# A change to a kernel

A Trainium2 kernel in Tile. Each change is traced through the code before it is run; then its result is given, and at the end why.

## The inputs

From the reference program:

~~~python
D_MODEL = 1024
BATCH = 1
SEQ = 512
DEPTH = 2
CTX_LEN = 256
GRID_W = 64
FOURIER_WIDTH = D_MODEL // 4
N_FOURIER_HEADS = 4
FOURIER_HEAD_DIM = FOURIER_WIDTH // N_FOURIER_HEADS
V_HEAD_DIM = 64
QK_NOPE_DIM = 64
QK_ROPE_DIM = 32
QK_HEAD_DIM = QK_NOPE_DIM + QK_ROPE_DIM
N_MLA_HEADS = (D_MODEL - FOURIER_WIDTH) // V_HEAD_DIM
MLA_WIDTH = N_MLA_HEADS * V_HEAD_DIM
Q_LORA_RANK = 384
KV_LORA_RANK = 128
MIX_WIDTH = FOURIER_WIDTH + MLA_WIDTH
IN_PROJ_WIDTH = FOURIER_WIDTH + Q_LORA_RANK + KV_LORA_RANK + QK_ROPE_DIM
D_FF = 2816
CONV_WIDTH = 3
ROPE_THETA = 10000.0
NORM_EPS = 1e-6
Q_BLOCK = 128
SOFTMAX_SCALE = QK_HEAD_DIM ** -0.5
N_MOD = 6
kernel_name = "hybrid_fourier_mla_convffn_dit"
_drawn_inputs = setup_inputs
def setup_inputs(seed: int = 0) -> dict:
    key = jax.random.key(seed)
    ks = jax.random.split(key, 24)
    f32 = jnp.float32
    def nrm(k, shape, scale):
        return jax.random.normal(k, shape, f32) * scale
    def gain(k, shape):
        return 1.0 + 0.02 * jax.random.normal(k, shape, f32)
    L, D = DEPTH, D_MODEL
    return {
        "x": jax.random.normal(ks[0], (BATCH, SEQ, D), f32),
        "c": jax.random.normal(ks[1], (BATCH, D), f32),
        "ctx": jax.random.normal(ks[2], (BATCH, CTX_LEN, D), f32),
        "c_ctx": jax.random.normal(ks[3], (D,), f32),
        "w_ada": nrm(ks[4], (L, D, N_MOD * D), 0.5 * D ** -0.5),
        "b_ada": nrm(ks[5], (L, N_MOD * D), 0.02),
        "g_mix": gain(ks[6], (L, D)),
        "w_in": nrm(ks[7], (L, D, IN_PROJ_WIDTH), D ** -0.5),
        "w_fourier": nrm(ks[8], (L, FOURIER_WIDTH, FOURIER_WIDTH), FOURIER_WIDTH ** -0.5),
        "b_fourier": nrm(ks[9], (L, FOURIER_WIDTH), 0.02),
        "g_q_a": gain(ks[10], (L, Q_LORA_RANK)),
        "w_q_b": nrm(ks[11], (L, Q_LORA_RANK, N_MLA_HEADS * QK_HEAD_DIM), Q_LORA_RANK ** -0.5),
        "g_kv_a": gain(ks[12], (L, KV_LORA_RANK)),
        "w_kv_b": nrm(ks[13], (L, KV_LORA_RANK, N_MLA_HEADS * (QK_NOPE_DIM + V_HEAD_DIM)), KV_LORA_RANK ** -0.5),
        "w_out": nrm(ks[14], (L, MIX_WIDTH, D), MIX_WIDTH ** -0.5),
        "g_ffn": gain(ks[15], (L, D)),
        "w_up": nrm(ks[16], (L, D, 2 * D_FF), D ** -0.5),
        "w_dw": nrm(ks[17], (L, CONV_WIDTH, 2 * D_FF), CONV_WIDTH ** -0.5),
        "b_dw": nrm(ks[18], (L, 2 * D_FF), 0.02),
        "w_down": nrm(ks[19], (L, D_FF, D), D_FF ** -0.5),
        "g_final": gain(ks[20], (D,)),
    }
def setup_inputs(seed=0):
    import zlib
    import numpy as np
    out = dict(_drawn_inputs(seed))
    spreads = {}
    factors = {'ctx': 4.223,
     'g_mix': 8.0,
     'b_fourier': 8.0,
     'g_q_a': 8.0,
     'g_kv_a': 8.0,
     'g_ffn': 6.201,
     'b_dw': 6.966,
     'g_final': 2.95}
    for name, (base, spread) in spreads.items():
        noise = np.random.default_rng([zlib.crc32(name.encode()), seed]).standard_normal(out[name].shape)
        drawn = base * np.exp(spread * noise) if base else spread * noise
        out[name] = __import__('jax').numpy.asarray(drawn.astype(out[name].dtype))
    for name, factor in factors.items():
        out[name] = (out[name] * factor).astype(out[name].dtype)
    return out
~~~

## The kernel

This version passes the check below.

~~~python
from contextlib import ExitStack
import numpy as np
import concourse.bass as bass
from concourse import mybir
from concourse.masks import make_identity
F32 = mybir.dt.float32
F32R = mybir.dt.float32r
AF = mybir.ActivationFunctionType
ALU = mybir.AluOpType
AX = mybir.AxisListType
DRAM = bass.MemoryType.DRAM
PSUM = bass.MemoryType.PSUM
P = 128
D = 1024
KD = D // P
NL, NC, NT = 512, 256, 768
DEPTH = 2
GRID_W = 64
FW = 256
HD = 64
ROPE = 32
QK = 96
NH = 12
NPAIR = NH // 2
QR = 384
D_FF = 2816
NFF = D_FF // P
EPS = 1e-6
SM_SCALE = float(QK ** -0.5)
THETA = 10000.0
LAT = (0, NL)
CTX = (NL, NT)
FULL = (0, NT)
V_BADA, V_GMIX, V_GFFN, V_GQ, V_GKV, V_BF = 0, 48, 56, 64, 67, 68
NVEC = 70
V_DW, V_BDW, NDW = 0, 132, 176
NF = 258
NFC = 130
def f(ap):
    return ap.bitcast(F32)
def bc(ap, n):
    return ap.unsqueeze(len(ap.shape)).to_broadcast(list(ap.shape) + [n])
class Emit:
    def __init__(self, ctx, tc, A):
        self.tc, self.nc, self.A = tc, tc.nc, A
        nc = self.nc
        e = ctx.enter_context
        self.cp = e(tc.tile_pool(name="cp", bufs=1))
        self.sb = e(tc.tile_pool(name="sb", bufs=1))
        self.ps = e(tc.tile_pool(name="ps", bufs=1, space=PSUM))
        self.dr = e(tc.tile_pool(name="dr", bufs=1, space=DRAM))
        self.uid = 0
    NB = 2
    def nm(self, s):
        self.uid += 1
        return f"{s}_{self.uid}"
    SLOTS = {"H": 16, "x": 8, "q": 8, "k": 8, "v": 6, "p": 9, "qs": 2, "wr": 3, "wh": 4, "wl": 4}
    def t(self, tag, dt=F32, shape=None):
        return self.sb.tile(shape or [P, NT], dt, name=self.nm(tag), tag=tag, bufs=self.SLOTS[tag])
    def big(self):
        return self.ps.tile([P, 1024], F32, name=self.nm("big"), tag="big", bufs=2)
    def sm(self):
        return self.ps.tile([P, 512], F32, name=self.nm("sm"), tag="sm", bufs=4)
    def weight(self, src, nk, m=P, heng="act", leng="dve", tags=("wh", "wl")):
        nc = self.nc
        raw = self.t("wr", F32, [P, nk, m])
        nc.sync.dma_start(out=raw, in_=src)
        step = max(1, 512 // m)
        parts = []
        for i, k0 in enumerate(range(0, nk, step)):
            k1 = min(nk, k0 + step)
            wh = self.t(tags[0], F32R, [P, k1 - k0, m])
            wl = self.t(tags[1], F32R, [P, k1 - k0, m])
            pick = lambda e: e if isinstance(e, str) else e[i % len(e)]
            self.split(wh, wl, raw[:, k0:k1, :], pick(heng), pick(leng))
            parts.append((wh, wl))
        return [(parts[k // step][0][:, k % step, :], parts[k // step][1][:, k % step, :]) for k in range(nk)]
    def split(self, h, l, x, heng="act", leng="dve"):
        nc = self.nc
        if heng == "act":
            nc.scalar.copy(out=h, in_=x)
        elif heng == "dve":
            nc.vector.tensor_copy(out=h, in_=x)
        else:
            nc.gpsimd.tensor_scalar(out=h, in0=x, scalar1=1.0, scalar2=1.0, op0=ALU.mult, op1=ALU.mult)
        eng = nc.vector if leng == "dve" else nc.gpsimd
        eng.tensor_tensor(out=l, in0=x, in1=f(h), op=ALU.subtract)
    def mm3(self, out, w, x, start, stop):
        mm = self.nc.tensor.matmul
        (wh, wl), (xh, xl) = w, x
        mm(out, wh, xh, start=start, stop=False)
        mm(out, wh, xl, start=False, stop=False)
        mm(out, wl, xh, start=False, stop=stop)
    def consts(self):
        nc, A = self.nc, self.A
        cp = self.cp
        self.cc = cp.tile([P, KD, 2], F32, name="cc")
        nc.sync.dma_start(out=self.cc, in_=A["c2"])
        self.sc = cp.tile([P, KD, 32], F32, name="sc")
        nc.vector.memset(self.sc, 0.0)
        nc.scalar.activation(out=self.sc[:, :, 0:2], in_=self.cc, func=AF.Silu)
        self.vec = []
        self.mod = []
        self.A1 = []
        self.A2 = []
        self.gq = []
        for l in range(DEPTH):
            self.vec.append(cp.tile([P, NVEC], F32, name=f"vec{l}"))
            self.mod.append(cp.tile([P, 48, 2], F32, name=f"mod{l}"))
            self.A1.append(cp.tile([P, KD, 2], F32, name=f"a1_{l}"))
            self.A2.append(cp.tile([P, KD, 2], F32, name=f"a2_{l}"))
            self.gq.append(cp.tile([P, 3], F32, name=f"gq{l}"))
        nc.sync.dma_start(out=self.vec[0], in_=A["vec"][0])
        self.ident = cp.tile([P, P], F32, name="ident")
        make_identity(nc, self.ident)
        self.ones = cp.tile([P, P], F32, name="ones")
        nc.vector.memset(self.ones, 1.0)
    def late_consts(self):
        nc, A, cp = self.nc, self.A, self.cp
        self.rope = cp.tile([P, 2, NL], F32, name="rope")
        nc.sync.dma_start(out=self.rope, in_=A["rope"])
        nc.sync.dma_start(out=self.vec[1], in_=A["vec"][1])
        self.gfin = cp.tile([P, KD], F32, name="gfin")
        nc.sync.dma_start(out=self.gfin, in_=A["g_final"])
        for l in range(DEPTH):
            nc.vector.tensor_scalar(out=self.gq[l], in0=self.vec[l][:, V_GQ:V_GQ + 3], scalar1=SM_SCALE, scalar2=None, op0=ALU.mult)
    def ada(self, l, ch, tags):
        nc = self.nc
        ws = []
        for k in range(KD):
            w = self.t(tags[k % len(tags)], F32, [P, 512])
            nc.sync.dma_start(out=w, in_=self.A["w_ada"][l, ch, k])
            ws.append(w)
        def run():
            acc = self.sm()
            for k in range(KD):
                g = k % 4
                nc.tensor.matmul(acc[32 * g:32 * g + 32, :], self.sc[:, k, :], ws[k], start=k < 4, stop=k >= 4)
            r = self.t(tags[0], F32, [P, 512])
            nc.scalar.copy(out=r, in_=acc)
            return lambda: fin(r)
        def fin(r):
            tp = self.sm()
            for q in range(4):
                nc.tensor.transpose(out=tp[:, q * P:(q + 1) * P], in_=r[:, q * P:(q + 1) * P], identity=self.ident)
            c0 = 4 * ch
            m = self.mod[l][:, c0:c0 + 4, :]
            view = tp.rearrange("p (q j s) -> p q s j", q=4, j=4)[:, :, 0:2, :]
            nc.vector.tensor_reduce(out=m, in_=view, axis=AX.X, op=ALU.add)
            nc.vector.tensor_tensor(out=m, in0=m, in1=bc(self.vec[l][:, V_BADA + c0:V_BADA + c0 + 4], 2), op=ALU.add)
            if ch in (2, 3, 8, 9):
                a, v = (self.A1[l], V_GMIX) if ch < 4 else (self.A2[l], V_GFFN)
                o = 4 * (ch % 2)
                nc.vector.scalar_tensor_tensor(out=a[:, o:o + 4, :], in0=m, scalar=1.0, in1=bc(self.vec[l][:, v + o:v + o + 4], 2), op0=ALU.add, op1=ALU.mult)
        return run
    def ada_rows(self):
        nc, A = self.nc, self.A
        cut = NT
        tiles = [(0, c) for c in range(40, 48)] + [(1, c) for c in range(48)]
        groups = [tiles[i:i + 3] for i in range(0, len(tiles), 3)]
        hold = {}
        def start():
            c0, c1, rest = (self.t("p") for _ in range(3))
            for s, c in enumerate((c0, c1)):
                nc.sync.dma_start(out=c, in_=A["c_row"][s:s + 1, :cut].to_broadcast([P, cut]))
                nc.sync.dma_start(out=rest[:, 256 * s:256 * s + 256], in_=A["c_row"][s:s + 1, cut:].to_broadcast([P, D - cut]))
            for c in (c0, c1, rest[:, :512]):
                nc.scalar.activation(out=c[:, :], in_=c[:, :], func=AF.Silu)
            hold["c"] = [(c0, rest[:, 0:256]), (c1, rest[:, 256:512])]
        def load(gi):
            n = len(groups[gi])
            ws = [self.t("p") for _ in range(n)]
            tail = self.t("p", F32, [P, 3, D - cut])
            nc.sync.dma_start(out=tail[:, :n, :], in_=A["w_ada_t"][gi, :, :n, cut:])
            for j in range(n):
                nc.sync.dma_start(out=ws[j], in_=A["w_ada_t"][gi, :, j, :cut])
            hold["w"] = [(ws[j], tail[:, j, :]) for j in range(n)]
        def dots(gi):
            n = len(groups[gi])
            part = self.sb.tile([P, 2, 3, 2], F32, name=self.nm("part"), tag="part", bufs=2)
            ws = hold.pop("w")
            junk = self.t("p")
            for j in range(n):
                for s in range(2):
                    for q in range(2):
                        w = ws[j][q]
                        nc.vector.scalar_tensor_tensor(out=junk[:, :w.shape[-1]], in0=w, scalar=1.0, in1=hold["c"][s][q], op0=ALU.mult, op1=ALU.mult, accum_out=part[:, q, j, s:s + 1])
            i = 0
            while i < n:
                l, c = groups[gi][i]
                m = len([g for g in groups[gi][i:] if g[0] == l])
                mod = self.mod[l][:, c:c + m, :]
                nc.vector.tensor_tensor(out=mod, in0=part[:, 0, i:i + m, :], in1=part[:, 1, i:i + m, :], op=ALU.add)
                nc.vector.tensor_tensor(out=mod, in0=mod, in1=bc(self.vec[l][:, V_BADA + c:V_BADA + c + m], 2), op=ALU.add)
                i += m
        def job(i):
            if i == 0:
                start()
            if i > 0:
                dots(i - 1)
            if i < len(groups):
                load(i)
            else:
                for a, c, v in ((self.A1[1], 8, V_GMIX), (self.A2[1], 32, V_GFFN)):
                    nc.vector.scalar_tensor_tensor(out=a, in0=self.mod[1][:, c:c + KD, :], scalar=1.0, in1=bc(self.vec[1][:, v:v + KD], 2), op0=ALU.add, op1=ALU.mult)
        return [lambda i=i: job(i) for i in range(len(groups) + 1)]
    def stat_begin(self, cnt):
        return {"acc": None, "n": 0, "cnt": cnt}
    def sq_add(self, st, xk):
        nc = self.nc
        sq = self.t("p")[:, :xk.shape[-1]]
        nc.scalar.activation(out=sq, in_=xk, func=AF.Square)
        eps = EPS * st["cnt"] / P
        if st["n"] == 0:
            st["acc"] = sq
        elif st["n"] == 1:
            nc.vector.scalar_tensor_tensor(out=sq, in0=st["acc"], scalar=eps, in1=sq, op0=ALU.add, op1=ALU.add)
            st["acc"] = sq
        else:
            nc.vector.tensor_tensor(out=st["acc"], in0=st["acc"], in1=sq, op=ALU.add)
        st["n"] += 1
    def stat_end(self, st):
        nc = self.nc
        acc, cnt = st["acc"], st["cnt"]
        n = acc.shape[-1]
        if st["n"] == 1:
            nc.vector.tensor_scalar(out=acc, in0=acc, scalar1=EPS * cnt / P, scalar2=None, op0=ALU.add)
        s = self.sm()[:, :n]
        nc.tensor.matmul(s, self.ones, acc, start=True, stop=True)
        y = self.t("p")[:, :n]
        u = self.t("p")[:, :n]
        nc.scalar.activation(out=y, in_=s, func=AF.Ln, scale=1.0 / cnt)
        nc.scalar.activation(out=y, in_=y, func=AF.Exp, scale=-0.5)
        nc.scalar.activation(out=u, in_=y, func=AF.Square)
        nc.vector.scalar_tensor_tensor(out=u, in0=s, scalar=-0.5 / cnt, in1=u, op0=ALU.mult, op1=ALU.mult)
        nc.vector.scalar_tensor_tensor(out=y, in0=u, scalar=1.5, in1=y, op0=ALU.add, op1=ALU.mult)
        return y
    def norm_apply(self, x, rstd, seg, a, b, s, H):
        nc = self.nc
        lo, hi = seg
        n = hi - lo
        for k in range(KD):
            v = self.t("qs")[:, :n]
            nc.vector.scalar_tensor_tensor(out=v, in0=x[k][:, lo:hi], scalar=a[:, k, s:s + 1], in1=rstd, op0=ALU.mult, op1=ALU.mult)
            h, l = H[k]
            nc.scalar.activation(out=h[:, lo:hi], in_=v, func=AF.Identity, bias=b[:, k, s:s + 1])
            nc.vector.scalar_tensor_tensor(out=l[:, lo:hi], in0=v, scalar=b[:, k, s:s + 1], in1=f(h)[:, lo:hi], op0=ALU.add, op1=ALU.subtract)
    def affine(self, x, k0, k1, s, seg, H):
        nc = self.nc
        lo, hi = seg
        for k in range(k0, k1):
            h, l = H[k]
            a, b = self.A1[0][:, k, s:s + 1], self.mod[0][:, k, s:s + 1]
            xk = x[k][:, lo:hi]
            nc.scalar.activation(out=h[:, lo:hi], in_=xk, func=AF.Identity, scale=a, bias=b)
            eng = nc.vector if k % 2 == 0 else nc.gpsimd
            eng.tensor_scalar(out=xk, in0=xk, scalar1=a, scalar2=b, op0=ALU.mult, op1=ALU.add)
            nc.vector.tensor_tensor(out=l[:, lo:hi], in0=xk, in1=f(h)[:, lo:hi], op=ALU.subtract)
    def norm_x(self, x, seg):
        lo, hi = seg
        st = self.stat_begin(D)
        for k in range(KD):
            self.sq_add(st, x[k][:, lo:hi])
        return self.stat_end(st)
    def hl(self, tag):
        return self.t(tag, F32R), self.t(tag, F32R)
    def xs(self, p, lo, hi):
        return p[0][:, lo:hi], p[1][:, lo:hi]
    def w_in(self, l, H, pre, fillers):
        nc, A = self.nc, self.A
        idx = {"kv": 0, "q0": 1, "q1": 2, "q2": 3, "f0": 4, "f1": 5}
        groups = [("kv", "q0"), ("q1",), ("q2",), ("f0",), ("f1",), ("kr",)] if l == 0 else [("q0", "q1"), ("q2",), ("kv",), ("kr",), ("f0",), ("f1",)]
        lat_only = lambda n: l == 1 and n[0] in "qf"
        raws, U, out = {}, [], {}
        for gi, names in enumerate(groups):
            accs, ws = {}, {}
            for n in names:
                segs = [LAT] if lat_only(n) else [LAT, CTX]
                if n not in ("q1", "f0") or len(names) == 2:
                    b = self.big()
                    accs[n] = [(b[:, lo:hi], lo, hi) for lo, hi in segs], [(b[:, :segs[-1][1]], 0, segs[-1][1])]
                else:
                    pc = [(self.sm()[:, :hi - lo], lo, hi) for lo, hi in segs]
                    accs[n] = pc, pc
                ws[n] = pre.get(n) or (self.weight(A["w_in"][l, idx[n]], KD, heng="pool") if n in idx else self.w_rope(l))
            for k in range(KD):
                for n in names:
                    for acc, lo, hi in accs[n][0]:
                        self.mm3(acc, ws[n][k], self.xs(H[k], lo, hi), k == 0, k == KD - 1)
            for n in names:
                if n[0] == "f":
                    h, lw = self.hl("v")
                    for a, lo, hi in accs[n][1]:
                        nc.scalar.copy(out=h[:, lo:hi], in_=a)
                        nc.vector.tensor_tensor(out=lw[:, lo:hi], in0=a, in1=f(h)[:, lo:hi], op=ALU.subtract)
                    U.append((h, lw))
                else:
                    r = raws[n] = self.t("p")
                    for a, lo, hi in accs[n][1]:
                        nc.scalar.copy(out=r[:, lo:hi], in_=a)
            if "kv" in names:
                out["ckv"] = self.lowrank_norm([raws["kv"]], self.vec[l][:, V_GKV:V_GKV + 1], P, [LAT, CTX])[0]
            if fillers:
                fillers.pop(0)()
            if "q2" in names:
                out["cq"] = self.lowrank_norm([raws["q0"], raws["q1"], raws["q2"]], self.gq[l], QR, [LAT] if l == 1 else [LAT, CTX])
            if names[0] == "q2":
                out["cs"] = self.dft_c()
                out["tabs"] = self.dft_tabs(0, "q", "k")
        out["U"], out["kr"] = U, raws["kr"]
        return out
    def w_rope(self, l):
        nc = self.nc
        raw = self.t("wr", F32, [P, KD, 1, ROPE])
        nc.sync.dma_start(out=raw, in_=self.A["w_rope"][l].unsqueeze(2))
        parts = []
        for k0 in (0, 4):
            wh, wl = (self.t(t, F32R, [P, 4, 4, ROPE]) for t in ("wh", "wl"))
            src = raw[:, k0:k0 + 4]
            for r in range(4):
                nc.gpsimd.tensor_scalar(out=wh[:, :, r:r + 1, :], in0=src, scalar1=1.0, scalar2=1.0, op0=ALU.mult, op1=ALU.mult)
                nc.gpsimd.tensor_tensor(out=wl[:, :, r:r + 1, :], in0=src, in1=f(wh)[:, :, r:r + 1, :], op=ALU.subtract)
            parts.append([w.rearrange("p k r m -> p k (r m)") for w in (wh, wl)])
        return [(parts[k // 4][0][:, k % 4, :], parts[k // 4][1][:, k % 4, :]) for k in range(KD)]
    def lowrank_norm(self, raws, g, cnt, segs):
        nc = self.nc
        outs = [self.hl("x") for _ in raws]
        for lo, hi in segs:
            st = self.stat_begin(cnt)
            for r in raws:
                self.sq_add(st, r[:, lo:hi])
            y = self.stat_end(st)
            for i, r in enumerate(raws):
                h, l = outs[i]
                nc.vector.scalar_tensor_tensor(out=r[:, lo:hi], in0=r[:, lo:hi], scalar=g[:, i:i + 1], in1=y, op0=ALU.mult, op1=ALU.mult)
                nc.scalar.copy(out=h[:, lo:hi], in_=r[:, lo:hi])
                nc.vector.tensor_tensor(out=l[:, lo:hi], in0=r[:, lo:hi], in1=f(h)[:, lo:hi], op=ALU.subtract)
        return outs
    def rot(self, raw):
        nc = self.nc
        sh = self.t("p")
        nc.vector.stream_shuffle(out=sh[:, :NL], in_=raw[:, :NL], mask=[(i + 16) % 32 for i in range(32)])
        nc.vector.tensor_tensor(out=sh[:, :NL], in0=sh[:, :NL], in1=self.rope[:, 1, :], op=ALU.mult)
        nc.gpsimd.tensor_tensor(out=raw[:, :NL], in0=raw[:, :NL], in1=self.rope[:, 0, :], op=ALU.mult)
        nc.vector.tensor_tensor(out=raw[:, :NL], in0=raw[:, :NL], in1=sh[:, :NL], op=ALU.add)
    def dft_c(self):
        raw, h, l = self.t("qs", F32, [P, 256]), self.t("v", F32R, [P, 256]), self.t("v", F32R, [P, 256])
        self.nc.sync.dma_start(out=raw, in_=self.A["dft_c"])
        self.split(h, l, raw)
        return h, l
    def dft_tabs(self, s, th, tl):
        src = self.A["dft_x"] if s else self.A["dft_l"]
        n, half = src.shape[0], src.shape[-1]
        tabs = []
        for i in range(n):
            raw = self.t("qs", F32, [P, 2, half])
            self.nc.sync.dma_start(out=raw, in_=src[i])
            h, l = self.t(th, F32R, [P, 2, half]), self.t(tl, F32R, [P, 2, half])
            self.split(h, l, raw)
            tabs.append((h, l))
        return tabs
    def fourier(self, l, o, segs, mix):
        nc, A = self.nc, self.A
        cs = o["cs"]
        wf = [self.weight(A["w_four"][l, m], 2) for m in range(2)]
        fT = [self.hl("p") for _ in range(2)]
        for lo, hi in segs:
            n = hi - lo
            tt = n // P
            half = n // 2 + 2
            tabs = o["tabs"] if lo == 0 else self.dft_tabs(1, "H", "H")
            AB = []
            for i in range(tt):
                ps = self.sm()
                for kt in range(2):
                    self.mm3(ps[:, kt * 256:(kt + 1) * 256], self.xs(o["U"][kt], lo + i * P, lo + (i + 1) * P), (cs[0], cs[1]), True, True)
                h, lw = self.t("H", F32R, [P, 512]), self.t("H", F32R, [P, 512])
                nc.scalar.copy(out=h, in_=ps)
                nc.vector.tensor_tensor(out=lw, in0=ps, in1=f(h), op=ALU.subtract)
                AB.append((h, lw))
            for kt in range(2):
                ev, od = self.sm(), self.sm()
                for part, acc in ((0, ev), (1, od)):
                    c0 = kt * 256 + part * P
                    for i in range(tt):
                        self.mm3(acc[:, :half], self.xs(AB[i], c0, c0 + P), (tabs[i][0][:, part, :], tabs[i][1][:, part, :]), i == 0, i == tt - 1)
                hf = n // 2
                raw = self.t("p")[:, :n]
                od_s = self.t("p")[:, :half]
                nc.scalar.copy(out=od_s, in_=od[:, :half])
                nc.vector.tensor_tensor(out=raw[:, 0:hf + 1], in0=ev[:, 0:hf + 1], in1=od_s[:, 0:hf + 1], op=ALU.add)
                nc.vector.tensor_tensor(out=raw[:, n - 1:hf:-1], in0=ev[:, 1:hf], in1=od_s[:, 1:hf], op=ALU.subtract)
                h, lw = fT[kt]
                self.split(h[:, lo:hi], lw[:, lo:hi], raw)
        for m in range(2):
            w = wf[m]
            b = self.big()
            for lo, hi in segs:
                for k in range(2):
                    self.mm3(b[:, lo:hi], w[k], self.xs(fT[k], lo, hi), k == 0, k == 1)
            hi = segs[-1][1]
            h, lw = mix[m]
            bias = self.vec[l][:, V_BF + m:V_BF + m + 1]
            nc.scalar.activation(out=h[:, :hi], in_=b[:, :hi], func=AF.Identity, bias=bias)
            nc.vector.scalar_tensor_tensor(out=lw[:, :hi], in0=b[:, :hi], scalar=bias, in1=f(h)[:, :hi], op0=ALU.add, op1=ALU.subtract)
    def attention(self, l, o, segs, mix, fillers):
        nc, A = self.nc, self.A
        nq = segs[-1][1]
        ckv, cq = o["ckv"], o["cq"]
        K = {}
        kr = o["kr"]
        self.rot(kr)
        krs = self.hl("p")
        self.split(krs[0], krs[1], kr)
        rope_at = [64, 32, 96, 0]
        rows = [slice(0, QK), slice(0, P), slice(0, P), slice(0, P)]
        Q = {}
        def fresh(c):
            K[c], Q[c] = self.hl("k"), self.hl("q")
            r = slice(64, 128) if c % 2 == 0 else slice(0, 64)
            for dst, src in zip(K[c], krs):
                nc.gpsimd.tensor_scalar(out=dst[r, :], in0=f(src)[r, :], scalar1=1.0, scalar2=1.0, op0=ALU.mult, op1=ALU.mult)
            if c:
                r = slice(rope_at[c] ^ 32, (rope_at[c] ^ 32) + 32)
                o = rope_at[c]
                zero = self.ident[r, o:o + 32].unsqueeze(1).to_broadcast([32, nq // 32, 32])
                for dst in Q[c]:
                    nc.gpsimd.tensor_scalar(out=dst[r, :nq].rearrange("p (a b) -> p a b", b=32), in0=zero, scalar1=1.0, scalar2=1.0, op0=ALU.mult, op1=ALU.mult)
        def heads(w, xin, dst, cuts):
            for lo, hi in cuts:
                acc = self.sm()[:, :hi - lo]
                for k in range(len(xin)):
                    self.mm3(acc, w[k], self.xs(xin[k], lo, hi), k == 0, k == len(xin) - 1)
                for j in range(2):
                    h, lw = dst[j]
                    r = slice(64 * j, 64 * j + 64)
                    nc.scalar.copy(out=h[r, lo:hi], in_=acc[r])
                    nc.vector.tensor_tensor(out=lw[r, lo:hi], in0=acc[r], in1=f(h)[r, lo:hi], op=ALU.subtract)
        ropeq = {}
        def project(p):
            c = 2 * (p % 2)
            if p < 2:
                fresh(c), fresh(c + 1)
            heads(self.weight(A["w_k"][l, p], 1, leng="pool"), [ckv], (K[c], K[c + 1]), (LAT, CTX))
            if p % 2 == 0:
                w = self.weight(A["w_q"][l, NPAIR + p // 2], 3, leng="pool")
                raw = ropeq["t"] = self.t("wr", F32, [P, NT])
                for lo, hi in segs:
                    acc = self.sm()[:, :hi - lo]
                    for k in range(3):
                        self.mm3(acc, w[k], self.xs(cq[k], lo, hi), k == 0, k == 2)
                    nc.scalar.copy(out=raw[:, lo:hi], in_=acc)
                self.rot(raw)
            heads(self.weight(A["w_q"][l, p], 3, leng="pool"), cq, (Q[c], Q[c + 1]), segs)
            for j in range(2):
                r = slice(rope_at[c + j], rope_at[c + j] + 32)
                h, lw = Q[c + j]
                self.split(h[r, :nq], lw[r, :nq], ropeq["t"][r, :nq], "pool", "pool")
        def scores(p, qt):
            q0 = qt * P
            Pn = []
            k0, nk = (0, NT) if q0 < NL else (NL, NC)
            for j in range(2):
                c = 2 * (p % 2) + j
                r = rows[c]
                (kh, kl), (qh, ql) = K[c], Q[c]
                if nk == NT:
                    b = self.big()
                    ranges = ((0, 512), (512, 768))
                else:
                    b = self.sm()
                    ranges = ((0, 256),)
                for lo, hi in ranges:
                    self.mm3(b[:, lo:hi], (qh[r, q0:q0 + P], ql[r, q0:q0 + P]), (kh[r, k0 + lo:k0 + hi], kl[r, k0 + lo:k0 + hi]), True, True)
                st = self.sb.tile([P, 4], F32, name=self.nm("st"), tag="st", bufs=6)
                nc.vector.tensor_reduce(out=st[:, 0:1], in_=b[:, :nk], axis=AX.X, op=ALU.max, negate=True)
                e = self.t("p")
                nc.scalar.activation(out=e[:, :nk], in_=b[:, :nk], func=AF.Exp, bias=st[:, 0:1], accum_out=st[:, 1:2])
                nc.vector.reciprocal(out=st[:, 2:3], in_=st[:, 1:2])
                nc.gpsimd.tensor_scalar(out=e[:, :nk], in0=e[:, :nk], scalar1=st[:, 2:3], scalar2=1.0, op0=ALU.mult, op1=ALU.mult)
                Pn.append(e)
            return p, qt, Pn, k0 // P, nk // P
        PT = {}
        def av(u):
            p, qt, Pn, t0, nt = u
            c = (qt % 2) * P
            if c == 0:
                for j in range(2):
                    PT[j] = [self.t("p" if j else "qs", F32, [P, 3, 2 * P]) for _ in range(0, nt, 3)]
            for j in range(2):
                for g, i0 in enumerate(range(0, nt, 3)):
                    n = min(nt, i0 + 3) - i0
                    tp = self.sm()[:, :n * P].rearrange("p (i q) -> p i q", q=P)
                    for i in range(n):
                        nc.tensor.transpose(out=tp[:, i, :], in_=Pn[j][:, (i0 + i) * P:(i0 + i + 1) * P], identity=self.ident)
                    eng = nc.scalar.copy if g == 0 else nc.vector.tensor_copy
                    eng(out=PT[j][g][:, :n, c:c + P], in_=tp)
            if c == 0:
                return
            acc = self.sm()[:, :2 * P]
            for i in range(nt):
                for j in range(2):
                    hd = (2 * p + j) * HD
                    nc.tensor.matmul(acc[64 * j:64 * j + 64], V[t0 + i][:, hd:hd + HD], PT[j][i // 3][:, i % 3, :], start=i == 0, stop=i == nt - 1)
            h, lw = mix[2 + p]
            q = slice((qt - 1) * P, (qt + 1) * P)
            nc.scalar.copy(out=h[:, q], in_=acc)
            nc.vector.tensor_tensor(out=lw[:, q], in0=acc, in1=f(h)[:, q], op=ALU.subtract)
        project(0)
        self.fourier(l, o, segs, mix)
        wv = [self.weight(A["w_v"][l, i], 1, 384)[0] for i in range(2)]
        V = []
        for tt in range(NT // P):
            v = self.t("v")
            for i in range(2):
                acc = self.sm()[:, :384]
                self.mm3(acc, self.xs(ckv, tt * P, tt * P + P), wv[i], True, True)
                (nc.scalar.copy if i == 0 else nc.vector.tensor_copy)(out=v[:, i * 384:i * 384 + 384], in_=acc)
            V.append(v)
        pend = []
        nqt = nq // P
        for p in range(NPAIR):
            mix[2 + p] = self.hl("H")
            for qt in range(nqt):
                u = scores(p, qt)
                if qt == 1 and p + 1 < NPAIR:
                    project(p + 1)
                if len(pend) >= 2:
                    av(pend.pop(0))
                pend.append(u)
                if fillers:
                    fillers.pop(0)()
        while pend:
            av(pend.pop(0))
    def load_x(self, segs, srcs):
        x = [self.t("x") for _ in range(KD)]
        for k in range(KD):
            for (lo, hi), src in zip(segs, srcs):
                self.nc.sync.dma_start(out=x[k][:, lo:hi], in_=src[:, k, :])
        return x
    def ln_exp(self):
        self.tc.keep_in_program_order(self.nc.scalar.preload_act_table_set("natural_log_exp_and_others"))
    def strm(self, lo):
        return 0 if lo < NL else 1
    def project_x(self, load, nk, src, gate, x, segs, done):
        nc = self.nc
        st = [self.stat_begin(D) for _ in segs] if done else None
        nb = self.NB
        order = [(m, (0, 1)) for m in range(nb)]
        order += [(m, (0,)) for m in range(nb, 8)] + [(m, (1,)) for m in range(7, nb - 1, -1)]
        if not done:
            order = [(m, tuple(range(len(segs)))) for m in range(KD)]
        ws = {}
        late = []
        def flush():
            while late:
                s, xm = late.pop(0)
                self.sq_add(st[s], xm)
                if st[s]["n"] == KD:
                    done(s, self.stat_end(st[s]))
        for m, ss in order:
            if m not in ws:
                ws = {**{a: b for a, b in ws.items() if a == m - 1}, m: load(m, ("v", "v") if done and m < 6 and ss == (1,) and m % 2 else ("wh", "wl"))}
            for s in ss:
                lo, hi = segs[s]
                acc = self.sm()[:, :hi - lo]
                for k in range(nk):
                    self.mm3(acc, ws[m][k], self.xs(src(k), lo, hi), k == 0, k == nk - 1)
                xm = x[m][:, lo:hi]
                c = self.strm(lo)
                nc.vector.scalar_tensor_tensor(out=xm, in0=acc, scalar=gate[:, m, c:c + 1], in1=xm, op0=ALU.mult, op1=ALU.add)
                if done:
                    flush()
                    late.append((s, xm))
        flush()
    def w_out(self, l, mix, x, segs, done):
        load = lambda m, tags: self.weight(self.A["w_out"][l, m], KD, leng=("dve", "pool"), tags=tags)
        self.project_x(load, KD, lambda k: mix[k], self.mod[l][:, 16:24, :], x, segs, done)
    def pre_up(self, l):
        return {i: [self.weight(self.A["w_up"][l, i, gv], KD, heng="pool", leng="pool", tags=("q", "k")) for gv in range(2)] for i in range(2)}
    def ffn(self, l, x, H, segs, fillers, pre, done):
        nc = self.nc
        vec = self.sb.tile([P, NDW], F32, name=self.nm("dw"), tag="dw", bufs=1)
        nc.sync.dma_start(out=vec, in_=self.A["dw"][l])
        gt = self.mod[l][:, 40:48, :]
        streams = [LAT, CTX] if segs[-1][1] == NT else [LAT]
        nt = segs[-1][1]
        G = {}
        groups = [(0, 7), (7, 14), (14, 22)]
        def up(i, pre):
            ys, bs = [], []
            ws = pre or [self.weight(self.A["w_up"][l, i, gv], KD) for gv in range(2)]
            for gv in range(2):
                if i % 2 == 0:
                    b = self.big()
                    bs.append({s: b[:, s[0]:s[1]] for s in streams})
                else:
                    bs.append({s: self.sm()[:, :s[1] - s[0]] for s in streams})
            loops = [(gv, k) for k in range(KD) for gv in range(2)] if i == 0 else [(gv, k) for gv in range(2) for k in range(KD)]
            def mms(gv, k, sg):
                s = streams[self.strm(sg[0])]
                self.mm3(bs[gv][s][:, sg[0] - s[0]:sg[1] - s[0]], ws[gv][k], self.xs(H[k], *sg), k == 0, k == KD - 1)
            if pre:
                for sg in segs:
                    for gv, k in loops:
                        mms(gv, k, sg)
            else:
                for gv in range(2):
                    for sg in segs:
                        for k in range(KD):
                            mms(gv, k, sg)
            for gv in range(2):
                ft = gv * NFF + i
                y = self.t("v")
                dw = lambda t: vec[:, V_DW + t * 44 + ft:V_DW + t * 44 + ft + 1]
                for s in streams:
                    s0, s1 = s
                    b = bs[gv][s]
                    n = s1 - s0
                    ys_ = y[:, s0:s1]
                    nc.scalar.activation(out=ys_, in_=b, func=AF.Identity, bias=vec[:, V_BDW + ft:V_BDW + ft + 1], scale=dw(1))
                    nc.vector.scalar_tensor_tensor(out=ys_[:, 1:n], in0=b[:, 0:n - 1], scalar=dw(0), in1=ys_[:, 1:n], op0=ALU.mult, op1=ALU.add)
                    nc.vector.scalar_tensor_tensor(out=ys_[:, 0:n - 1], in0=b[:, 1:n], scalar=dw(2), in1=ys_[:, 0:n - 1], op0=ALU.mult, op1=ALU.add)
                if gv == 0:
                    nc.scalar.activation(out=y[:, :nt], in_=y[:, :nt], func=AF.Silu)
                ys.append(y)
            nc.vector.tensor_tensor(out=ys[1][:, :nt], in0=ys[0][:, :nt], in1=ys[1][:, :nt], op=ALU.mult)
            h, lw = self.t("q", F32R), self.t("k", F32R)
            self.split(h[:, :nt], lw[:, :nt], ys[1][:, :nt])
            G[i] = (h, lw)
        def down(g0, g1, last):
            load = lambda m, tags: self.weight(self.A["w_down"][l, m, :, g0:g1, :], g1 - g0, leng=("dve", "pool") if last else "dve", tags=tags)
            self.project_x(load, g1 - g0, lambda k: G[g0 + k], gt, x, segs if last or len(streams) == 2 else [LAT], done if last else None)
        nxt = 0
        for gi, (g0, g1) in enumerate(groups):
            lastg = gi == len(groups) - 1
            while nxt < min(NFF, g1 + (0 if lastg else 1)):
                up(nxt, pre.get(nxt))
                nxt += 1
                if fillers:
                    fillers.pop(0)()
            if lastg:
                while fillers:
                    fillers.pop(0)()
                self.ln_exp()
                down(g0, g1, True)
                return
            down(g0, g1, False)
    def program(self):
        nc, A = self.nc, self.A
        self.consts()
        x = [self.t("x") for _ in range(KD)]
        idx = {"kv": 0, "q0": 1, "q1": 2, "q2": 3}
        def begin(s, seg, src):
            lo, hi = seg
            for k in range(KD):
                nc.sync.dma_start(out=x[k][:, lo:hi], in_=src[:, k, :])
            rstd = self.norm_x(x, seg)
            for k in range(KD):
                eng = nc.gpsimd if k % 4 == 3 else nc.vector
                eng.tensor_tensor(out=x[k][:, lo:hi], in0=x[k][:, lo:hi], in1=rstd, op=ALU.mult)
        self.ln_exp()
        begin(0, LAT, A["xT"])
        H = [self.hl("H") for _ in range(KD)]
        runs = [self.ada(0, ch, "qkv") for ch in (2, 0)]
        for r in runs:
            r()()
        self.affine(x, 0, 4, 0, LAT, H)
        pre = {n: self.weight(A["w_in"][0, idx[n]], KD) for n in ("kv", "q0")}
        begin(1, CTX, A["ctxT"])
        self.affine(x, 0, 4, 1, CTX, H)
        runs = [self.ada(0, ch, "qkv") for ch in (3, 1)]
        pre["q1"] = self.weight(A["w_in"][0, idx["q1"]], KD, heng="pool", tags=("k", "v"))
        for r in runs:
            r()()
        self.affine(x, 4, 8, 0, LAT, H)
        self.affine(x, 4, 8, 1, CTX, H)
        self.late_consts()
        spill = None
        for l in range(DEPTH):
            first = l == 0
            segs = [LAT, CTX] if first else [LAT]
            fl = self.ada_jobs(0, range(4, 8), "qk") if first else []
            o = self.w_in(l, H, pre, fl)
            while fl:
                fl.pop(0)()
            mix = {m: self.hl("H") for m in range(2)}
            fl = self.ada_jobs(0, range(8, 10), "H") if first else []
            self.attention(l, o, segs, mix, fl)
            x = self.load_x(segs, [A["xT"], A["ctxT"]] if first else [spill])
            fsegs = segs if first else [(0, 256), (256, 512)]
            pre = self.pre_up(l)
            def normed(s, rstd):
                self.norm_apply(x, rstd, fsegs[s], self.A2[l], self.mod[l][:, 24:32, :], s if first else 0, mix)
            self.w_out(l, mix, x, fsegs, normed)
            nxt = {}
            def next_layer(s, rstd):
                if s == 0:
                    nxt["H"] = [self.hl("H") for _ in range(KD)]
                self.norm_apply(x, rstd, fsegs[s], self.A1[1], self.mod[1][:, 0:8, :], s, nxt["H"])
                if s == 0:
                    nxt["spill"] = self.dr.tile([P, KD, NL], F32, name="spill")
                    for k in range(KD):
                        nc.sync.dma_start(out=nxt["spill"][:, k, :], in_=x[k][:, :NL])
            def final(s, rstd):
                lo, hi = fsegs[s]
                for k in range(KD):
                    y = self.t("p")[:, :hi - lo]
                    nc.vector.scalar_tensor_tensor(out=y, in0=x[k][:, lo:hi], scalar=self.gfin[:, k:k + 1], in1=rstd, op0=ALU.mult, op1=ALU.mult)
                    nc.sync.dma_start(out=A["out"][:, k, lo:hi], in_=y)
            fl = self.ada_rows() if first else []
            self.ffn(l, x, mix, fsegs, fl, pre, next_layer if first else final)
            if first:
                H, pre, spill = nxt["H"], {}, nxt["spill"]
    def ada_jobs(self, l, chunks, tags):
        hold = {}
        def job(c):
            fin = hold.pop("fin", None)
            if fin:
                fin()
            run = hold.pop("run", None)
            if run:
                hold["fin"] = run()
            if c is not None:
                hold["run"] = self.ada(l, c, tags)
        return [lambda c=c: job(c) for c in list(chunks) + [None, None]]
def dft_tables(n):
    half = n // 2 + 2
    i = np.arange(n)[:, None] * np.arange(half)[None, :]
    ang = 2.0 * np.pi * (i % n) / n
    sc = 1.0 / np.sqrt(n)
    t = np.stack([np.cos(ang) * sc, np.sin(ang) * sc], axis=1)
    t[:, :, n // 2 + 1:] = 0.0
    return t.astype(np.float32).reshape(n // P, P, 2, half)
def shape_constants():
    k = np.arange(HD)
    ang = 2.0 * np.pi * ((k[:, None] * k[None, :]) % HD) / HD
    c = np.zeros((P, 256), np.float64)
    for g in range(2):
        s = slice(64 * g, 64 * g + 64)
        c[s, 64 * g:64 * g + 64] = np.cos(ang) / np.sqrt(HD)
        c[s, 128 + 64 * g:192 + 64 * g] = -np.sin(ang) / np.sqrt(HD)
    rows = NL // GRID_W
    nf = ROPE // 4
    inv = np.float32(THETA) ** (-np.arange(nf, dtype=np.float32) / np.float32(nf))
    r = np.repeat(np.arange(rows, dtype=np.float32), GRID_W)
    q = np.tile(np.arange(GRID_W, dtype=np.float32), rows)
    a = np.concatenate([r[:, None] * inv, q[:, None] * inv], axis=-1).astype(np.float32)
    cos, sin = np.cos(a.astype(np.float64)).T, np.sin(a.astype(np.float64)).T
    rope = np.stack([np.concatenate([cos, cos]), np.concatenate([-sin, sin])], axis=1)
    rope = np.tile(rope, (4, 1, 1)).astype(np.float32)
    return {
        "dft_l": dft_tables(NL),
        "dft_x": dft_tables(NC),
        "dft_c": c.astype(np.float32),
        "rope": np.ascontiguousarray(rope),
    }
def mtiles(w, k):
    n = w.shape[-1] // P
    return w.reshape(DEPTH, k, P, n, P).transpose(0, 3, 2, 1, 4)
def feat(v):
    return v.reshape(-1, P).T
def layout(i):
    i = {k: np.asarray(v) for k, v in i.items()}
    a = shape_constants()
    a["xT"] = i["x"][0].reshape(NL, KD, P).transpose(2, 1, 0)
    a["ctxT"] = i["ctx"][0].reshape(NC, KD, P).transpose(2, 1, 0)
    a["c2"] = np.stack([feat(i["c"][0]), feat(i["c_ctx"])], axis=-1)
    a["w_ada"] = i["w_ada"].reshape(DEPTH, KD, P, 12, 512).transpose(0, 3, 1, 2, 4)
    a["w_ada"] = a["w_ada"][:1, :10]
    cols = np.concatenate([i["w_ada"][0][:, 40 * P:], i["w_ada"][1]], axis=1)
    cols = np.concatenate([cols, cols[:, -P:]], axis=1)
    a["w_ada_t"] = cols.reshape(D, -1, 3, P).transpose(1, 3, 2, 0)
    a["c_row"] = np.concatenate([i["c"], i["c_ctx"][None]], axis=0)
    a["vec"] = np.stack([np.concatenate([
        feat(i["b_ada"][l]), feat(i["g_mix"][l]), feat(i["g_ffn"][l]), feat(i["g_q_a"][l]),
        feat(i["g_kv_a"][l]), feat(i["b_fourier"][l])], axis=1) for l in range(DEPTH)])
    a["dw"] = np.stack([np.concatenate([feat(i["w_dw"][l]), feat(i["b_dw"][l])], axis=1) for l in range(DEPTH)])
    w = i["w_in"]
    a["w_in"] = mtiles(np.concatenate([w[..., 640:768], w[..., 256:640], w[..., 0:256]], axis=-1), KD)
    a["w_rope"] = w[..., 768:800].reshape(DEPTH, KD, P, ROPE).transpose(0, 2, 1, 3)
    q = i["w_q_b"].reshape(DEPTH, QR, NH, QK)
    order = [4 * g + h for g in range(NH // 4) for h in (3, 1, 0, 2)]
    q = np.concatenate([q[..., :64].reshape(DEPTH, QR, 768), q[:, :, order, 64:].reshape(DEPTH, QR, 384)], axis=-1)
    a["w_q"] = mtiles(q, 3)
    kv = i["w_kv_b"].reshape(DEPTH, P, NH, 128)
    a["w_k"] = kv[..., :64].reshape(DEPTH, P, NPAIR, P).transpose(0, 2, 1, 3)
    a["w_v"] = kv[..., 64:].reshape(DEPTH, P, 2, 384).transpose(0, 2, 1, 3)
    a["w_four"] = mtiles(i["w_fourier"], 2)
    a["w_out"] = mtiles(i["w_out"], KD)
    a["w_up"] = mtiles(i["w_up"], KD).reshape(DEPTH, 2, NFF, P, KD, P).transpose(0, 2, 1, 3, 4, 5)
    a["w_down"] = mtiles(i["w_down"], NFF)
    a["g_final"] = feat(i["g_final"])
    return {k: np.ascontiguousarray(v) for k, v in a.items()}
def kernel(**inputs):
    import concourse.bacc as bacc
    import concourse.tile as tile
    from concourse.bass_utils import run_bass_kernel_spmd
    arrays = layout(inputs)
    nc = bacc.Bacc("TRN2", target_bir_lowering=False, num_devices=1)
    A = {}
    for name, v in arrays.items():
        A[name] = nc.dram_tensor(f"in_{name}", v.shape, mybir.dt.from_np(v.dtype), kind="ExternalInput").ap()
    A["out"] = nc.dram_tensor("out_0", (P, KD, NL), F32, kind="ExternalOutput").ap()
    with tile.TileContext(nc, schedule_with_timeline_sim=True) as tc, ExitStack() as ctx:
        Emit(ctx, tc, A).program()
    r = run_bass_kernel_spmd(nc, [{f"in_{k}": v for k, v in arrays.items()}], core_ids=[0])
    o = r.results[0]["out_0"]
    return np.ascontiguousarray(o.transpose(2, 1, 0).reshape(1, NL, D))
~~~

## The check

Each version is built for the chip and then run in the instruction-level simulator with its race detector on. The run must end, and the outputs must be finite and agree with the reference within bounds. A version can fail by a data race, a semaphore race, a deadlock, NaN or inf, wrong values, a read of memory that it has not written, or a refusal by the build. The simulator fills memory that was never written with NaN and refuses most reads of bytes that still belong to an earlier tile. Tile gives a tile its slot at its first write; tiles of one tag take their slots in the order in which the code first writes them, while other ready work may be reordered; a deadlock over slots is found when the kernel is built.

## Change 1, to the kernel above

~~~diff
--- before.py
+++ after.py
@@ -26,6 +26,7 @@
 D_FF = 2816
 NFF = D_FF // P
 EPS = 1e-6
+OFF = 50
 SM_SCALE = float(QK ** -0.5)
 THETA = 10000.0
 LAT = (0, NL)
@@ -269,10 +270,15 @@
     def w_in(self, l, H, pre, fillers):
         nc, A = self.nc, self.A
         idx = {"kv": 0, "q0": 1, "q1": 2, "q2": 3, "f0": 4, "f1": 5}
-        groups = [("kv", "q0"), ("q1",), ("q2",), ("f0",), ("f1",), ("kr",)] if l == 0 else [("q0", "q1"), ("q2",), ("kv",), ("kr",), ("f0",), ("f1",)]
+        groups = [("kv", "q0"), ("q1",), ("q2",), ("kr",), ("f0",), ("f1",)] if l == 0 else [("q0", "q1"), ("q2",), ("kv",), ("kr",), ("f0",), ("f1",)]
         lat_only = lambda n: l == 1 and n[0] in "qf"
         raws, U, out = {}, [], {}
         for gi, names in enumerate(groups):
+            if names[0] == "kr":
+                out["kr"] = self.key_rope(l, H)
+                if fillers:
+                    fillers.pop(0)()
+                continue
             accs, ws = {}, {}
             for n in names:
                 segs = [LAT] if lat_only(n) else [LAT, CTX]
@@ -282,7 +288,7 @@
                 else:
                     pc = [(self.sm()[:, :hi - lo], lo, hi) for lo, hi in segs]
                     accs[n] = pc, pc
-                ws[n] = pre.get(n) or (self.weight(A["w_in"][l, idx[n]], KD, heng="pool") if n in idx else self.w_rope(l))
+                ws[n] = pre.get(n) or self.weight(A["w_in"][l, idx[n]], KD, heng="pool")
             for k in range(KD):
                 for n in names:
                     for acc, lo, hi in accs[n][0]:
@@ -307,22 +313,36 @@
             if names[0] == "q2":
                 out["cs"] = self.dft_c()
                 out["tabs"] = self.dft_tabs(0, "q", "k")
-        out["U"], out["kr"] = U, raws["kr"]
+        out["U"] = U
         return out
-    def w_rope(self, l):
-        nc = self.nc
-        raw = self.t("wr", F32, [P, KD, 1, ROPE])
-        nc.sync.dma_start(out=raw, in_=self.A["w_rope"][l].unsqueeze(2))
-        parts = []
-        for k0 in (0, 4):
-            wh, wl = (self.t(t, F32R, [P, 4, 4, ROPE]) for t in ("wh", "wl"))
-            src = raw[:, k0:k0 + 4]
-            for r in range(4):
-                nc.gpsimd.tensor_scalar(out=wh[:, :, r:r + 1, :], in0=src, scalar1=1.0, scalar2=1.0, op0=ALU.mult, op1=ALU.mult)
-                nc.gpsimd.tensor_tensor(out=wl[:, :, r:r + 1, :], in0=src, in1=f(wh)[:, :, r:r + 1, :], op=ALU.subtract)
-            parts.append([w.rearrange("p k r m -> p k (r m)") for w in (wh, wl)])
-        return [(parts[k // 4][0][:, k % 4, :], parts[k // 4][1][:, k % 4, :]) for k in range(KD)]
-    def lowrank_norm(self, raws, g, cnt, segs):
+    def key_rope(self, l, H):
+        nc = self.nc
+        raw = self.t("wr", F32, [P, KD, ROPE])
+        nc.sync.dma_start(out=raw, in_=self.A["w_rope"][l])
+        w = (self.hl("k") if True else (self.t("wh", F32R, [P, KD, ROPE]), self.t("wl", F32R, [P, KD, ROPE])))
+        w = [x.rearrange("p (k m) -> p k m", m=ROPE)[:, :KD, :] if len(x.shape) == 2 else x for x in w]
+        self.split(w[0], w[1], raw, "pool", "pool")
+        r = self.t("p")
+        part = self.t("p")
+        fold = self.t("p", F32, [P, 5, ROPE])
+        nc.vector.tensor_reduce(out=fold[:, 4, :], in_=self.ident.rearrange("p (g m) -> p m g", g=4), axis=AX.X, op=ALU.add)
+        nc.vector.tensor_copy(out=fold[:, 0:4, :], in_=fold[:, 4:5, :].to_broadcast([P, 4, ROPE]))
+        for lo, hi in (LAT, CTX):
+            acc = self.sm()[:, :hi - lo]
+            for i in range(3 * KD):
+                g, (a, c) = i % 4, ((0, 0), (0, 1), (1, 0))[i // KD]
+                k = i % KD
+                nc.tensor.matmul(acc[32 * g:32 * g + 32], w[a][:, k, :], H[k][c][:, lo:hi], start=i < 4, stop=i >= 3 * KD - 4)
+            nc.scalar.copy(out=part[:, lo:hi], in_=acc)
+        for lo, hi in (LAT, CTX):
+            acc = self.sm()[:, :hi - lo]
+            nc.tensor.matmul(acc, fold[:, 0:4, :].rearrange("p g m -> p (g m)"), part[:, lo:hi], start=True, stop=True)
+            nc.scalar.copy(out=r[:, lo:hi], in_=acc)
+        return r
+    def lowrank_norm(self, *a):
+        with self.tc.high_priority(offset=OFF):
+            return self.lowrank_norm_(*a)
+    def lowrank_norm_(self, raws, g, cnt, segs):
         nc = self.nc
         outs = [self.hl("x") for _ in raws]
         for lo, hi in segs:
~~~

### Trace

1. Hunks in order.
 - `OFF = 50`: a constant, read only by the new `high_priority` wrapper.
 - `groups` for l == 0: `("kr",)` moves from sixth place to fourth, ahead of `f0` and `f1`. The l == 1 order is unchanged.
 - The loop gains a `kr` branch that calls `key_rope`, pops one filler and continues.
 - `ws[n]` loses its `w_rope` arm, and `out["kr"]` is set in the branch.
 - `w_rope` goes and `key_rope` arrives. It uses one `wr` tile, two `k` tiles, three `p` tiles and four `sm` tiles (PSUM).
 - `lowrank_norm` becomes a wrapper around `lowrank_norm_`, with the same body.

2. Names and shapes in `key_rope`. `self.hl("k")` gives two [128, 768] F32R tiles. `rearrange("p (k m) -> p k m", m=ROPE)` gives [128, 24, 32], and `[:, :KD, :]` leaves [128, 8, 32], which matches `raw` [P, KD, ROPE]. The source `w_rope[l]` is `(P, KD, ROPE)` by the transpose (0, 2, 1, 3). `if True` always takes the `k` arm, so the `wh`/`wl` arm is dead. Both split operations run on gpsimd, SBUF to SBUF, which is legal. `raws["kr"]` is no longer read, and `attention` still finds `o["kr"]`. Closed.

3. Is the packed accumulation right? i runs 0..23 with g = i % 4, and each matmul writes partitions 32g..32g+31. `start=i < 4` opens each quadrant once (i = 0, 1, 2, 3), and `stop=i >= 20` closes each once (20..23). The Trainium skill's page on PSUM states that the zero region covers the bank in only those quadrants that the matmul writes, so the second `start` does not clear the first quadrant's bits. The pairs are i 0..7 (wh, xh), 8..15 (wh, xl) and 16..23 (wl, xh), each with k = i % 8 going through 0..7. All 24 products are summed, six in each quadrant. Closed by the `start=i < 4` expression.

4. Is the fold right? `ident` viewed as "p (g m) -> p m g" and reduced over g gives 1 where p % 32 == m. It goes to `fold[:, 4, :]` and is copied to blocks 0..3. The matmul then gives, at output row 32g+m, the sum of `part` over p % 32 == m, so all four 32-row groups hold the whole key rope. That is the layout the old replicated weights gave. `part` is written over [0, 512) and [512, 768) before it is read. `fold` is 160 fp32 per partition, inside a 768-element `p` slot. Values close.

5. Can the two `k` tiles get slots in layer 0? `SLOTS["k"]` is 8. The users of `k` in `w_in` at l == 0 are the fillers `ada_jobs(0, range(4, 8), "qk")`, `dft_tabs(0, "q", "k")` and now `key_rope`. In `ada`, `tags[k % len(tags)]` with "qk" gives k = 1, 3, 5, 7 to tag `k`: four tiles per chunk. `dft_tabs(0, ...)` has n = 512/128 = 4, so four `k` tiles. The earlier `pre["q1"]`, with tags ("k", "v"), holds two `k` tiles, last read by the `q1` group's matmuls.

6. Filler trace; the jobs are 4, 5, 6, 7, None, None.
 - Group 0 (kv, q0) pops job 4: `hold["run"] = self.ada(0, 4, ...)`, which loads four `k` tiles for chunk 4.
 - Group 1 (q1) pops job 5: runs chunk 4, so its weights are read, then loads chunk 5, four `k` tiles.
 - Group 2 (q2) pops job 6: fin of 4, run of 5, then loads chunk 6, four `k` tiles. The same trip then reaches `names[0] == "q2"` and writes the four `k` tiles of the DFT tables.
 - Group 3 (kr) calls `key_rope` first, and only after it returns pops job 7, whose `run()` is the first reader of chunk 6's weights.

7. Slot count at `key_rope`. Chunks 4 and 5 and `pre["q1"]` have had their last reads earlier in the code, so those slots can free. Chunk 6 holds 4, because its readers `nc.tensor.matmul(acc[32 * g:32 * g + 32, :], self.sc[:, k, :], ws[k], ...)` come in job 7. The DFT tables hold 4; their readers are in `fourier`, after `U` from groups f0 and f1. That is 4 + 4 = 8 of 8. `key_rope`'s first write to a `k` tile, the gpsimd `tensor_scalar` into `w[0]`, has no slot.

8. Can the holders let go by reordering? The DFT readers need `U`, and hence the f0 and f1 groups, and further `sm` tiles after `key_rope`'s. Chunk 6's readers depend on `self.sc` and the loaded `ws`, both ready, and on `acc = self.sm()`. That `sm` tile is first written in code after the four `sm` tiles of `key_rope`, and tiles of one tag take their slots in the code's order. `key_rope`'s first `sm` tile is first written by the matmul that reads `w[0]`. So `w[0]` waits for a `k` slot, that slot waits for chunk 6's matmuls, those wait for an `sm` place behind `key_rope`'s accumulators, and these wait for `w[0]`. The cycle is closed by data and slots alone, so no schedule avoids it.

9. Did the earlier order meet the same thing? There `w_rope` took `wh`/`wl`, and the group after q2 was f0, whose weights also use `wh`/`wl`. Job 7 then ran chunk 6 before loading chunk 7's four `k` tiles, so at most eight were held and the readers always came first. The move and the tag together make the cycle.

10. Layer 1: `fl` is empty, so `k` holds the four DFT tiles and the two from `key_rope`. `project(0)` then takes four for heads 0 and 1, after `key_rope`'s matmuls have read theirs: 4 + 4 = 8. No block there.

11. `lowrank_norm` wrapper: does the priority offset break order? `high_priority` changes which ready instruction is picked; data dependences and slot order remain. The printed lines give no fault, and it cannot free a `k` slot.

12. Weighing. The arithmetic, PSUM quadrants and operands of `key_rope` hold. The fault is the ninth and tenth `k` tile requested in layer 0 while chunk 6 of the modulation and the DFT tables fill all eight slots, with chunk 6's reader placed behind `key_rope` through tag `sm`. It is certain on every schedule and met while the kernel is being built, before any value exists. The forecast is a deadlock over slots.

Verdict before the run: it deadlocks (chance of passing: 4 in 100).

### Result

The version deadlocked.

~~~text
DeadlockException: Deadlock detected!
Tile dw_2413_12607 (needed by I-12608, InstDMACopy from kernel.py::604) is waiting for a slot of tag 'dw' of pool 'sb' (bufs=1); all of that tag's slots are held by dw_1004_4450.
Tile x_862_3722 (needed by I-3730, InstDMACopy from kernel.py::559) is waiting for a slot of tag 'x' of pool 'sb' (bufs=8); all of that tag's slots are held by x_110_535, x_111_536, x_159_758, x_160_759, x_161_760, x_162_761, x_163_762, x_164_763.
Tile qs_299_1356 (needed by I-1357, InstDMACopy from kernel.py::377) is waiting for a slot of tag 'qs' of pool 'sb' (bufs=2); all of that tag's slots are held by qs_189_840, qs_296_1350.
Tile q_190_842 (needed by I-844, InstTensorCopy from kernel.py::82) is waiting for a slot of tag 'q' of pool 'sb' (bufs=8); all of that tag's slots are held by q_150_740, q_151_742, q_153_746, q_155_750, q_157_754, q_181_824, q_184_830, q_187_836.
If the tiles on a line above must be live at the same time, raise bufs= for their tag or give some of them another tag.
  line 825, in kernel: with tile.TileContext(nc, schedule_with_timeline_sim=True) as tc, ExitStack() as ctx:
~~~

## Trying a fix

Steps 5 to 8 found the circle but charged it to `k` alone. The message's `q` line shows another link: `q_190_842`, likely the fourth DFT table, finds eight `q` slots held. By code order these are `q_150_740`, the row `r` of chunk 5, four weights of chunk 6 (151 to 157) and three tables (181, 184, 187). Job 7 releases the first five, through `sm` tiles placed behind those of `key_rope`. Its first matmul needs `self.hl("k")`, whose `k` slots come after the fourth table's low half, which needs `q_190_842`. The line `w = (self.hl("k") if True else ...` sets this off. One repair is to supply weight tiles that wait for neither tables nor fillers. `wh`/`wl` do, as in the old `w_rope`.

~~~diff
--- before.py
+++ after.py
@@ -320,6 +320,5 @@
         raw = self.t("wr", F32, [P, KD, ROPE])
         nc.sync.dma_start(out=raw, in_=self.A["w_rope"][l])
-        w = (self.hl("k") if True else (self.t("wh", F32R, [P, KD, ROPE]), self.t("wl", F32R, [P, KD, ROPE])))
-        w = [x.rearrange("p (k m) -> p k m", m=ROPE)[:, :KD, :] if len(x.shape) == 2 else x for x in w]
+        w = self.t("wh", F32R, [P, KD, ROPE]), self.t("wl", F32R, [P, KD, ROPE])
         self.split(w[0], w[1], raw, "pool", "pool")
         r = self.t("p")
~~~

The `wh` and `wl` slots are freed by the kv and q0 matmuls, which wait for no filler, so `key_rope` fills its accumulators and job 7 can release `q` and `k`. Each tile has 256 elements per partition inside a 512-element slot, so no space is added. The filler order stays as it was. The risk left is a fault hidden so far: the packed 32-row float32r matmuls, or the three `p` tiles beside those of the norm; both look sound. Chance of passing: 88 in 100.

The patched version was refused by the build.

~~~text
DOES NOT COMPILE: (Matmult: I-859)Source Kernel "kernel:"File "kernel.py",line 334 [INTERNAL_ERROR] [NCC_IXCG864] ISA check failed
 6# 0x00005632899EC59B in bin/walrus_driver
[cut]
~~~

### A second try, on top of the first

The first fault is gone: the slots were dealt out and the build went on to code generation, where a second fault, hidden by the deadlock, shows. `Matmult: I-859` at line 334 fails the ISA check (NCC_IXCG864); the rest is cut. Counted from the `dft_tabs` load, line 377 before the first patch removed a line, 334 is the packed matmul of `key_rope`. Its operands are F32R and its output is 32 rows at 32g. The Trainium skill's page on PSUM states that float32r matmuls force the full column group, so a 32-column tile likely cannot be encoded. The packed matmuls of `ada` and `av` use F32 and build; every other F32R matmul has 128 output rows. A repair must read the same bytes as F32, which keeps the packing; replicated weights would undo it.

~~~diff
--- before.py
+++ after.py
@@ -332,5 +332,5 @@
                 g, (a, c) = i % 4, ((0, 0), (0, 1), (1, 0))[i // KD]
                 k = i % KD
-                nc.tensor.matmul(acc[32 * g:32 * g + 32], w[a][:, k, :], H[k][c][:, lo:hi], start=i < 4, stop=i >= 3 * KD - 4)
+                nc.tensor.matmul(acc[32 * g:32 * g + 32], f(w[a])[:, k, :], f(H[k][c])[:, lo:hi], start=i < 4, stop=i >= 3 * KD - 4)
             nc.scalar.copy(out=part[:, lo:hi], in_=acc)
         for lo, hi in (LAT, CTX):
~~~

With both operands viewed through `f`, the matmul takes the form that `ada` already builds: F32, 32 output rows at 32g, up to 512 columns, opened once per quadrant. The halves keep their bytes, so the 24 products and the fold give the same key rope, and no tile or order changes. The remaining risks are a refusal with another cause, since the message is cut, and values not yet compared; steps 3 and 4 make the latter unlikely. Chance of passing: 90 in 100.

The patched version passed the check.

The pass confirms that tiles in `wh`/`wl` end the deadlock and that F32 views end the refusal; the patched version was not run on a chip. It cures both faults and keeps the move, packing and fold; it gives up the `k` tiles and F32R operands. "both look sound" was false: the packed F32R matmul was refused. "A repair must read the same bytes as F32" is too strong: for the weights, F32 `raw` was open too.

## Why change 1 failed

Two rules decide the case. The first, given with the check, is that tiles of one tag are first written in code order. A tile that waits for a slot must therefore not stand, through another tag, in front of the job that frees that slot. Here `sm` placed job 7 behind `key_rope`, and `k` placed `key_rope` behind the fourth table, which waited for a `q` slot that job 7 had to free.

Before the change the f0 group stood before job 7. It takes `sm` tiles too, but its weights are in `wh`/`wl`, so it could run while the table waited. The repair gives `key_rope` the same footing.

The second rule concerns float32r, whose matmuls force the full column group, as the Trainium skill's page on PSUM states. That this is why the 32-column matmul was refused is inferred; the same packing on F32 views builds. The old `w_rope` was protected by its four copies of the weights, 128 columns in all.

On a chip. The build stops while the instructions are being ordered, so no program exists and nothing reaches a chip.

The trace in hindsight. Step 8 decided the deadlock: the order of `sm` and the wait of `w[0]` hold. Its link "`w[0]` waits for a `k` slot" misses what was short in the stall, a `q` slot.

Step 7, "The DFT tables hold 4" and "8 of 8", is false for the stall: three tables were in place, seven `k` tiles. Step 12, "fill all eight slots", repeats this. Step 6 counted chunk 6's `k` tiles, but no step counted the `q` tiles: with `r` they come to nine, so the fourth table waits for job 7. By the code it waited so before the change too, without a circle. By the count the `k` shortage would still stand with one more `q` slot; that was not run.

Step 9's "The move and the tag together" is borne out as to the tag: the first try kept the move and the `sm` accumulators, dropped the tag, and the deadlock went. The tag without the move was not run.

Step 12's "operands of `key_rope` hold" is false: step 3 settled the quadrants and the sums, but no step asked whether F32R operands allow a 32-row output. With F32 views the outputs of the patched version agree, which bears out steps 3 and 4. The `high_priority` wrapper stayed in and passed, in line with step 11.

To carry over. When a tile is put under a tag shared with prefetched weights, count every tag those jobs use, result tiles included, and check whether the new code sits, by another tag's order such as PSUM, in front of the job that frees the slots. When a matmul is packed into part of the array's columns, check the operand type as well as the quadrants.
